# A change to a kernel

A Trainium2 kernel in Tile. Each change is traced through the code before it is run; then its result is given, and at the end why.

## The inputs

From the reference program:

~~~python
D_MODEL = 1024
BATCH = 1
SEQ = 512
DEPTH = 2
CHUNK = 64
N_MIXERS = 2
N_ATTN_LAYERS = (DEPTH + 1) // 2
N_REC_LAYERS = DEPTH // 2
N_HEADS = 16
HEAD_DIM = D_MODEL // N_HEADS
LEFT_CHUNKS = 8
BAND_CHUNKS = LEFT_CHUNKS + 1
BAND = BAND_CHUNKS * CHUNK
MAX_REL_DIST = 128
N_REL = 2 * MAX_REL_DIST + 1
NEG_INF = -1e30
D_RNN = D_MODEL
N_RG_BLOCKS = 8
RG_BLOCK = D_RNN // N_RG_BLOCKS
CONV_WIDTH = 4
RG_C = 8.0
D_FF = 4 * D_MODEL
RMS_EPS = 1e-6
kernel_name = "hybrid_chunk_attn_rglru_trunk"
_drawn_inputs = setup_inputs
def setup_inputs(seed: int = 0) -> dict:
    key = jax.random.key(seed)
    ks = jax.random.split(key, 20)
    nrm = lambda k, shape, s: jax.random.normal(k, shape, jnp.float32) * s
    x = jax.random.normal(ks[0], (BATCH, SEQ, D_MODEL), jnp.float32)
    norm_mix = 1.0 + nrm(ks[1], (DEPTH, D_MODEL), 0.05)
    norm_mlp = 1.0 + nrm(ks[2], (DEPTH, D_MODEL), 0.05)
    attn_w_qkv = nrm(ks[3], (N_ATTN_LAYERS, D_MODEL, 3 * D_MODEL), D_MODEL ** -0.5)
    attn_w_o = nrm(ks[4], (N_ATTN_LAYERS, D_MODEL, D_MODEL), D_MODEL ** -0.5)
    attn_rel_bias = nrm(ks[5], (N_ATTN_LAYERS, N_HEADS, N_REL), 0.2)
    rec_w_in = nrm(ks[6], (N_REC_LAYERS, D_MODEL, 2 * D_RNN), D_MODEL ** -0.5)
    rec_b_in = nrm(ks[7], (N_REC_LAYERS, 2 * D_RNN), 0.02)
    rec_conv_w = nrm(ks[8], (N_REC_LAYERS, CONV_WIDTH, D_RNN), CONV_WIDTH ** -0.5)
    rec_conv_b = nrm(ks[9], (N_REC_LAYERS, D_RNN), 0.02)
    rec_w_ga = nrm(ks[10], (N_REC_LAYERS, N_RG_BLOCKS, RG_BLOCK, RG_BLOCK), RG_BLOCK ** -0.5)
    rec_b_ga = nrm(ks[11], (N_REC_LAYERS, N_RG_BLOCKS, RG_BLOCK), 0.02)
    rec_w_gx = nrm(ks[12], (N_REC_LAYERS, N_RG_BLOCKS, RG_BLOCK, RG_BLOCK), RG_BLOCK ** -0.5)
    rec_b_gx = nrm(ks[13], (N_REC_LAYERS, N_RG_BLOCKS, RG_BLOCK), 0.02)
    a0 = jax.random.uniform(ks[14], (N_REC_LAYERS, D_RNN), jnp.float32, 0.81, 0.998)
    s0 = a0 ** (1.0 / RG_C)
    rec_a_param = jnp.log(s0) - jnp.log1p(-s0)
    rec_w_o = nrm(ks[15], (N_REC_LAYERS, D_RNN, D_MODEL), D_RNN ** -0.5)
    rec_b_o = nrm(ks[16], (N_REC_LAYERS, D_MODEL), 0.02)
    mlp_w1 = nrm(ks[17], (DEPTH, D_MODEL, D_FF), D_MODEL ** -0.5)
    mlp_w2 = nrm(ks[18], (DEPTH, D_FF, D_MODEL), D_FF ** -0.5)
    norm_final = 1.0 + nrm(ks[19], (D_MODEL,), 0.05)
    return {"x": x, "norm_mix": norm_mix, "norm_mlp": norm_mlp,
            "attn_w_qkv": attn_w_qkv, "attn_w_o": attn_w_o, "attn_rel_bias": attn_rel_bias,
            "rec_w_in": rec_w_in, "rec_b_in": rec_b_in, "rec_conv_w": rec_conv_w,
            "rec_conv_b": rec_conv_b, "rec_w_ga": rec_w_ga, "rec_b_ga": rec_b_ga,
            "rec_w_gx": rec_w_gx, "rec_b_gx": rec_b_gx, "rec_a_param": rec_a_param,
            "rec_w_o": rec_w_o, "rec_b_o": rec_b_o,
            "mlp_w1": mlp_w1, "mlp_w2": mlp_w2, "norm_final": norm_final}
def setup_inputs(seed=0):
    import zlib
    import numpy as np
    out = dict(_drawn_inputs(seed))
    spreads = {}
    factors = {'rec_b_ga': 34.979, 'rec_b_gx': 8.0, 'rec_b_o': 4.962}
    for name, (base, spread) in spreads.items():
        noise = np.random.default_rng([zlib.crc32(name.encode()), seed]).standard_normal(out[name].shape)
        drawn = base * np.exp(spread * noise) if base else spread * noise
        out[name] = __import__('jax').numpy.asarray(drawn.astype(out[name].dtype))
    for name, factor in factors.items():
        out[name] = (out[name] * factor).astype(out[name].dtype)
    return out
~~~

## The kernel

This version passes the check below.

~~~python
from contextlib import ExitStack
import numpy as np
import concourse.bass as bass
import concourse.tile as tile
from concourse import mybir
from concourse._compat import with_exitstack
from concourse.masks import make_identity
F32 = mybir.dt.float32
F32R = mybir.dt.float32r
AF = mybir.ActivationFunctionType
ALU = mybir.AluOpType
P = 128
T = 512
D = 1024
KT = D // P
NH = 16
HD = 64
DFF = 4096
U = 256
EPS = 1e-6
NEG = -1e30
C_MIX0, C_MLP0, C_MIX1, C_MLP1, C_FIN = 0, 8, 16, 24, 32
C_BIN, C_CW, C_CB, C_BGA, C_BGX, C_AP, C_BO = 40, 56, 88, 96, 104, 112, 120
def f(ap):
    return ap.bitcast(F32)
@with_exitstack
def trunk(ctx: ExitStack, tc: tile.TileContext, xT, cols, win, wqkv, wo, rwin, rga, rgx, rwo, w1, w2, out):
    nc = tc.nc
    V, S, G, PE = nc.vector, nc.scalar, nc.gpsimd, nc.tensor
    per = ctx.enter_context(tc.tile_pool(name="per", bufs=1))
    wraw = ctx.enter_context(tc.tile_pool(name="wraw", bufs=3))
    wsp = ctx.enter_context(tc.tile_pool(name="wsp", bufs=5))
    wk = ctx.enter_context(tc.tile_pool(name="wk", bufs=2))
    ps = ctx.enter_context(tc.tile_pool(name="ps", bufs=4, space=bass.MemoryType.PSUM))
    def mmp(name):
        return ps.tile([P, T], F32, name=name, tag="mm")
    def atp(name):
        return ps.tile([P, T], F32, name=name, tag="at")
    cst = per.tile([P, P], F32, name="cst")
    hT = [per.tile([P, T], F32, name=f"hT{k}") for k in range(KT)]
    hnH = [per.tile([P, T], F32R, name=f"hnH{k}") for k in range(KT)]
    hnL = [per.tile([P, T], F32R, name=f"hnL{k}") for k in range(KT)]
    ident = per.tile([P, P], F32, name="ident")
    ones = per.tile([P, P], F32, name="ones")
    epsb = per.tile([P, 1], F32, name="epsb")
    nc.scalar.dma_start(cst, cols)
    for k in range(KT):
        nc.sync.dma_start(hT[k], xT[k * P : (k + 1) * P, :])
    make_identity(nc, ident)
    G.memset(ones, 1.0)
    G.memset(epsb, EPS)
    plan = []
    state = {"next": 0, "ready": []}
    AHEAD = 4
    HK = 4
    def fetch():
        i = state["next"]
        state["next"] += 1
        src, r0, c0 = plan[i]
        raw = wraw.tile([P, HK, U], F32, name=f"wr{i}", tag="wr")
        H = wsp.tile([P, HK, U], F32R, name=f"wh{i}", tag="wh")
        L = wsp.tile([P, HK, U], F32R, name=f"wl{i}", tag="wl")
        nc.sync.dma_start(raw, src[r0 : r0 + HK * P, c0 : c0 + U].rearrange("(k p) c -> p k c", p=P))
        S.copy(H, raw)
        V.tensor_sub(L, raw, f(H))
        state["ready"].append((H, L))
    def want(n=2):
        while len(state["ready"]) < n + AHEAD and state["next"] < len(plan):
            fetch()
        got = [state["ready"].pop(0) for _ in range(n)]
        return (lambda k, c: got[k // HK][0][:, k % HK, c]), (lambda k, c: got[k // HK][1][:, k % HK, c])
    def add(src, r0, c0, nk):
        for h in range(0, nk, HK):
            plan.append((src, r0 + h * P, c0))
    for g in range(4):
        for part in range(3):
            add(wqkv, 0, part * D + g * U, KT)
        if g % 2 == 1:
            for u in range(4):
                add(wo, (g // 2) * 512, u * U, 4)
    def add_mlp(layer):
        a = [(w1[layer], 0, g * D + u * U, KT) for g in range(4) for u in range(4)]
        b = [(w2[layer], g * D, u * U, KT) for g in range(4) for u in range(4)]
        seq = a[:4]
        for i in range(12):
            seq += [a[4 + i], b[i]]
        for s_ in seq + b[12:]:
            add(*s_)
    add_mlp(0)
    for u in range(8):
        add(rwin, 0, u * U, KT)
    for u in range(4):
        add(rwo, 0, u * U, KT)
    add_mlp(1)
    def mm3(acc, WH, WL, XH, XL, start, stop):
        PE.matmul(acc, WH, XL, start=start, stop=False)
        PE.matmul(acc, WH, XH, start=False, stop=False)
        PE.matmul(acc, WL, XH, start=False, stop=stop)
    class Norm:
        def __init__(self, name, gain):
            self.name, self.gain, self.acc = name, gain, None
        def feed(self, k, split=True):
            if split:
                g = cst[:, self.gain + k : self.gain + k + 1]
                S.activation(hnH[k], hT[k], AF.Copy, scale=g)
                V.scalar_tensor_tensor(hnL[k], hT[k], g, f(hnH[k]), ALU.mult, ALU.subtract)
            if self.acc is None:
                self.acc = wk.tile([P, T], F32, name=f"{self.name}acc", tag="nacc")
                S.activation(self.acc, hT[k], AF.Square)
            else:
                sq = wk.tile([P, T], F32, name=f"{self.name}sq{k}", tag="nsq")
                S.activation(sq, hT[k], AF.Square)
                V.tensor_add(self.acc, self.acc, sq)
        def rstd(self):
            acc = mmp(f"{self.name}ss")
            PE.matmul(acc, ones, self.acc, start=True, stop=True)
            std = wk.tile([P, T], F32, name=f"{self.name}std", tag="nstd", bufs=1)
            S.activation(std, acc, AF.Sqrt, bias=epsb, scale=1.0 / D)
            r = wk.tile([P, T], F32, name=f"{self.name}r", tag="nr")
            V.reciprocal(r, std)
            return r
    n0 = Norm("n0", C_MIX0)
    for k in range(KT):
        n0.feed(k)
    r0 = n0.rstd()
    rt = wk.tile([P, 4], F32, name="rt", bufs=1)
    rps = mmp("rps")
    for t in range(4):
        PE.matmul(rps[:, 2 * t : 2 * t + 2], n0.acc[:, t * P : (t + 1) * P], ones[:, 0:2], start=True, stop=True)
    S.activation(rt, rps[:, 0:8:2], AF.Sqrt, bias=epsb, scale=1.0 / D)
    V.reciprocal(rt, rt)
    nm1 = Norm("nm1", C_MLP0)
    with ExitStack() as actx:
        ab = actx.enter_context(tc.tile_pool(name="ab", bufs=1))
        a2 = actx.enter_context(tc.tile_pool(name="a2", bufs=2))
        oHL = {}
        for g in range(4):
            bias = ab.tile([P, 4, T], F32, name=f"bias{g}", tag="bias")
            nc.scalar.dma_start(bias[:, :, 2 * P :], win[4 * g : 4 * g + 4].rearrange("h p j -> p h j"))
            for h in range(4):
                G.tensor_copy(bias[:, h, 0 : 2 * P], bias[:, h, 2 * P : 2 * P + 1].to_broadcast([P, 2 * P]))
            G.memset(bias[0:HD, :, T - HD :], NEG)
            q, kk = {}, {}
            WH, WL = want()
            for j in range(2):
                acc = mmp(f"q{g}{j}")
                c = slice(j * P, (j + 1) * P)
                for k in range(KT):
                    mm3(acc, WH(k, c), WL(k, c), hnH[k], hnL[k], k == 0, k == KT - 1)
                tmp = a2.tile([P, T], F32, name=f"tq{g}{j}", tag="tmp")
                V.scalar_tensor_tensor(tmp, acc, HD**-0.5, r0, ALU.mult, ALU.mult)
                for hh in range(2):
                    own = slice(hh * HD, (hh + 1) * HD)
                    oth = slice((1 - hh) * HD, (2 - hh) * HD)
                    qt_ = ab.tile([P, T], F32R, name=f"q{g}{j}{hh}", tag=f"q{hh}", bufs=2)
                    S.copy(qt_[own], tmp[own])
                    V.tensor_sub(qt_[oth], tmp[own], f(qt_[own]))
                    q[j, hh] = qt_
            WH, WL = want()
            for j in range(2):
                acc = mmp(f"k{g}{j}")
                c = slice(j * P, (j + 1) * P)
                for k in range(KT):
                    mm3(acc, WH(k, c), WL(k, c), hnH[k], hnL[k], k == 0, k == KT - 1)
                tmp = a2.tile([P, T], F32, name=f"tk{g}{j}", tag="tmp")
                V.tensor_mul(tmp, acc, r0)
                for hh in range(2):
                    own = slice(hh * HD, (hh + 1) * HD)
                    oth = slice((1 - hh) * HD, (2 - hh) * HD)
                    kh = ab.tile([P, T], F32R, name=f"kh{g}{j}{hh}", tag=f"kh{hh}", bufs=2)
                    kl = ab.tile([P, T], F32R, name=f"kl{g}{j}{hh}", tag=f"kl{hh}", bufs=2)
                    S.copy(kh[own], tmp[own])
                    V.tensor_copy(kh[oth], tmp[own])
                    V.tensor_sub(kl[own], tmp[own], f(kh[own]))
                    V.tensor_copy(kl[oth], f(kl[own]))
                    kk[j, hh] = (kh, kl)
            WH, WL = want()
            vt = ab.tile([P, 4, 2, 4, HD], F32R, name=f"v{g}", tag="v", bufs=2)
            for t in range(4):
                acc = mmp(f"v{g}{t}")
                ts_ = slice(t * P, (t + 1) * P)
                for k in range(KT):
                    mm3(acc[:, :U], hnH[k][:, ts_], hnL[k][:, ts_], WH(k, slice(0, U)), WL(k, slice(0, U)), k == 0, k == KT - 1)
                av = acc[:, :U].rearrange("p (j h d) -> p j h d", j=2, h=2)
                for hh in range(2):
                    S.activation(vt[:, t, :, 3 * hh, :], av[:, :, hh, :], AF.Copy, scale=rt[:, t : t + 1])
                    V.scalar_tensor_tensor(
                        vt[:, t, :, 1 + hh, :], av[:, :, hh, :], rt[:, t : t + 1],
                        f(vt[:, t, :, 3 * hh, :]), ALU.mult, ALU.subtract,
                    )
            seg = [0, P, 3 * P, 6 * P]
            for j in range(2):
                o = a2.tile([P, T], F32, name=f"o{g}{j}", tag="o", bufs=1)
                for hh in range(2):
                    nm = f"{g}{j}{hh}"
                    kh, kl = kk[j, hh]
                    s0, s1, s2 = atp(f"s0{nm}"), atp(f"s1{nm}"), atp(f"s2{nm}")
                    sc = [s0[:, 0:P], s0[:, P : 3 * P], s1[:, : 3 * P], s2]
                    pt = a2.tile([P, 10 * P], F32, name=f"p{nm}", tag="p")
                    mx = a2.tile([P, 4], F32, name=f"mx{nm}", tag="mx")
                    sm = a2.tile([P, 4], F32, name=f"sm{nm}", tag="sm")
                    for t in range(4):
                        n = (t + 1) * P
                        PE.matmul(sc[t], q[j, hh][:, t * P : n], kl[:, :n], start=True, stop=False)
                        PE.matmul(sc[t], q[j, hh][:, t * P : n], kh[:, :n], start=False, stop=True)
                        V.tensor_tensor_reduce(
                            out=pt[:, seg[t] : seg[t] + n], in0=sc[t], in1=bias[:, 2 * j + hh, T - n :],
                            scale=1.0, scalar=-3.0e38, op0=ALU.add, op1=ALU.max, accum_out=mx[:, t : t + 1],
                        )
                    V.tensor_scalar(mx, mx, -1.0, None, ALU.mult)
                    for t in range(4):
                        n = (t + 1) * P
                        S.activation(
                            pt[:, seg[t] : seg[t] + n], pt[:, seg[t] : seg[t] + n], AF.Exp,
                            bias=mx[:, t : t + 1], accum_out=sm[:, t : t + 1],
                        )
                    V.reciprocal(sm, sm)
                    for t in range(4):
                        n = (t + 1) * P
                        V.tensor_scalar(pt[:, seg[t] : seg[t] + n], pt[:, seg[t] : seg[t] + n], sm[:, t : t + 1], None, ALU.mult)
                    x0, x1, x2 = atp(f"x0{nm}"), atp(f"x1{nm}"), atp(f"x2{nm}")
                    dst = {}
                    for t in range(4):
                        dst[0, t] = (x0, t * P)
                        if t >= 1:
                            dst[1, t] = (x1, (t - 1) * P)
                        if t >= 2:
                            dst[2, t] = (x2, (t - 2) * P)
                    dst[3, 3] = (x1, 3 * P)
                    for kt in range(4):
                        for t in range(kt, 4):
                            b, c = dst[kt, t]
                            PE.transpose(b[:, c : c + P], pt[:, seg[t] + kt * P : seg[t] + (kt + 1) * P], ident)
                    pH = a2.tile([P, 10 * P], F32R, name=f"pH{nm}", tag="pH")
                    pL = a2.tile([P, 10 * P], F32R, name=f"pL{nm}", tag="pL")
                    for b, c, n in ((x0, 0, T), (x1, T, T), (x2, 2 * T, 2 * P)):
                        S.copy(pH[:, c : c + n], b[:, :n])
                        V.tensor_sub(pL[:, c : c + n], b[:, :n], f(pH[:, c : c + n]))
                    pseg = [(0, 512), (512, 384), (1024, 256), (896, 128)]
                    oa = mmp(f"oa{nm}")
                    for kt in range(4):
                        c, n = pseg[kt]
                        vv = vt[:, kt, j, 2 * hh : 2 * hh + 2, :].rearrange("p s d -> p (s d)")
                        PE.matmul(oa[:, T - n :], vv, pL[:, c : c + n], start=kt == 0, stop=False)
                        PE.matmul(oa[:, T - n :], vv, pH[:, c : c + n], start=False, stop=kt == 3)
                    own = slice(hh * HD, (hh + 1) * HD)
                    oth = slice((1 - hh) * HD, (2 - hh) * HD)
                    ax = a2.tile([P, T], F32, name=f"ax{nm}", tag="ax", bufs=1)
                    S.copy(ax[own], oa[oth])
                    V.tensor_add(o[own], oa[own], ax[own])
                oH = ab.tile([P, T], F32R, name=f"oH{g}{j}", tag="oH", bufs=4)
                oL = ab.tile([P, T], F32R, name=f"oL{g}{j}", tag="oL", bufs=4)
                S.copy(oH, o)
                V.tensor_sub(oL, o, f(oH))
                oHL[2 * g + j] = (oH, oL)
            if g % 2 == 1:
                for u in range(4):
                    WH, WL = want(1)
                    for i in range(2):
                        m = 2 * u + i
                        acc = mmp(f"wo{g}{m}")
                        c = slice(i * P, (i + 1) * P)
                        for k in range(4):
                            oH, oL = oHL[4 * (g // 2) + k]
                            mm3(acc, WH(k, c), WL(k, c), oH, oL, k == 0, k == 3)
                        V.tensor_add(hT[m], acc, hT[m])
                        if g == 3:
                            nm1.feed(m)
    def mlp(ly, norm, nxt):
        r = norm.rstd()
        with tc.tile_pool(name=f"z{ly}", bufs=2) as zp:
            z = {}
            def up(g, u):
                WH, WL = want()
                for i in range(2):
                    fi = 2 * u + i
                    acc = mmp(f"u{ly}{g}{fi}")
                    c = slice(i * P, (i + 1) * P)
                    for k in range(KT):
                        mm3(acc, WH(k, c), WL(k, c), hnH[k], hnL[k], k == 0, k == KT - 1)
                    t1 = zp.tile([P, T], F32, name=f"t1{ly}{g}{fi}", tag="t1")
                    V.scalar_tensor_tensor(t1, acc, 0.0, r, ALU.max, ALU.mult)
                    t2 = zp.tile([P, T], F32, name=f"t2{ly}{g}{fi}", tag="t2")
                    S.activation(t2, t1, AF.Square)
                    zH = zp.tile([P, T], F32R, name=f"zH{ly}{g}{fi}", tag=f"zH{fi}")
                    zL = zp.tile([P, T], F32R, name=f"zL{ly}{g}{fi}", tag=f"zL{fi}")
                    V.tensor_copy(zH, t2)
                    V.tensor_sub(zL, t2, f(zH))
                    z[g, fi] = (zH, zL)
            def down(g, u):
                WH, WL = want()
                for i in range(2):
                    m = 2 * u + i
                    acc = mmp(f"d{ly}{g}{m}")
                    c = slice(i * P, (i + 1) * P)
                    for k in range(KT):
                        zH, zL = z[g, k]
                        mm3(acc, WH(k, c), WL(k, c), zH, zL, k == 0, k == KT - 1)
                    V.tensor_add(hT[m], acc, hT[m])
                    if g == 3:
                        nxt(m)
            for u in range(4):
                up(0, u)
            for g in range(3):
                for u in range(4):
                    up(g + 1, u)
                    down(g, u)
            for u in range(4):
                down(3, u)
    n1 = Norm("n1", C_MIX1)
    mlp(0, nm1, n1.feed)
    nm2 = Norm("nm2", C_MLP1)
    rr = n1.rstd()
    with ExitStack() as rctx:
        rb = rctx.enter_context(tc.tile_pool(name="rb", bufs=1))
        r2 = rctx.enter_context(tc.tile_pool(name="r2", bufs=2))
        ap = cst[:, C_AP : C_AP + KT]
        e = rb.tile([P, KT], F32, name="spe")
        ng = rb.tile([P, KT], F32, name="spn")
        zz = rb.tile([P, KT], F32, name="spz")
        z2 = rb.tile([P, KT], F32, name="spz2")
        sp4 = rb.tile([P, KT], F32, name="sp4")
        V.tensor_scalar(ng, ap, -1.0, None, ALU.mult)
        V.tensor_tensor(e, ap, ng, ALU.max)
        S.activation(e, e, AF.Exp, scale=-1.0)
        V.tensor_scalar(zz, e, 2.0, None, ALU.add)
        V.reciprocal(zz, zz)
        V.tensor_mul(zz, zz, e)
        V.tensor_mul(z2, zz, zz)
        V.tensor_scalar(sp4, z2, 1.0 / 17.0, 1.0 / 15.0, ALU.mult, ALU.add)
        for c in (13.0, 11.0, 9.0, 7.0, 5.0, 3.0, 1.0):
            V.tensor_mul(sp4, sp4, z2)
            V.tensor_scalar(sp4, sp4, 1.0 / c, None, ALU.add)
        V.tensor_mul(sp4, sp4, zz)
        V.tensor_scalar(ng, ng, 0.0, 4.0, ALU.max, ALU.mult)
        V.scalar_tensor_tensor(sp4, sp4, 8.0, ng, ALU.mult, ALU.add)
        t2s, ixc, hs = {}, {}, {}
        for u in range(4):
            graw = r2.tile([P, 2, 2, P], F32, name=f"graw{u}", tag="graw", bufs=1)
            gH = r2.tile([P, 2, 2, P], F32R, name=f"gH{u}", tag="gH")
            gL = r2.tile([P, 2, 2, P], F32R, name=f"gL{u}", tag="gL")
            for n, src in enumerate((rga, rgx)):
                nc.scalar.dma_start(graw[:, n], src[2 * u : 2 * u + 2].rearrange("n c e -> c n e"))
            S.copy(gH, graw)
            V.tensor_sub(gL, graw, f(gH))
            WH, WL = want()
            for i in range(2):
                c = 2 * u + i
                acc = mmp(f"xb{c}")
                cc = slice(i * P, (i + 1) * P)
                for k in range(KT):
                    mm3(acc, WH(k, cc), WL(k, cc), hnH[k], hnL[k], k == 0, k == KT - 1)
                xp = r2.tile([P, T + 4], F32, name=f"xp{c}", tag="xp")
                V.tensor_mul(xp[:, 3 : T + 3], acc, rr)
                G.memset(xp[:, 0:3], 0.0)
                S.activation(xp[:, 3 : T + 3], xp[:, 3 : T + 3], AF.Identity, bias=cst[:, C_BIN + c : C_BIN + c + 1])
                xc = r2.tile([P, T], F32, name=f"xc{c}", tag="xc")
                S.activation(
                    xc, xp[:, 0:T], AF.Identity, bias=cst[:, C_CB + c : C_CB + c + 1], scale=cst[:, C_CW + c : C_CW + c + 1]
                )
                for tap in range(1, 4):
                    w = cst[:, C_CW + 8 * tap + c : C_CW + 8 * tap + c + 1]
                    V.scalar_tensor_tensor(xc, xp[:, tap : tap + T], w, xc, ALU.mult, ALU.add)
                xcH = r2.tile([P, T], F32R, name=f"xcH{c}", tag="xcH")
                xcL = r2.tile([P, T], F32R, name=f"xcL{c}", tag="xcL")
                S.copy(xcH, xc)
                V.tensor_sub(xcL, xc, f(xcH))
                ga, gx = atp(f"ga{c}"), atp(f"gx{c}")
                mm3(ga, gH[:, 0, i], gL[:, 0, i], xcH, xcL, True, True)
                mm3(gx, gH[:, 1, i], gL[:, 1, i], xcH, xcL, True, True)
                t2 = rb.tile([P, T], F32, name=f"rt2{c}")
                ig = rb.tile([P, T], F32, name=f"ig{c}")
                S.activation(t2, ga, AF.Sigmoid, bias=cst[:, C_BGA + c : C_BGA + c + 1])
                S.activation(ig, gx, AF.Sigmoid, bias=cst[:, C_BGX + c : C_BGX + c + 1])
                S.activation(t2, t2, AF.Tanh, scale=sp4[:, c : c + 1])
                V.scalar_tensor_tensor(ig, ig, 2.0, xc, ALU.mult, ALU.mult)
                t2s[c], ixc[c] = t2, ig
        for c in range(KT):
            t2 = t2s[c]
            qv = r2.tile([P, T], F32, name=f"qv{c}", tag="qv", bufs=1)
            V.tensor_scalar(qv, t2, 1.0, None, ALU.add)
            V.reciprocal(qv, qv)
            sq = r2.tile([P, T], F32, name=f"sqt{c}", tag="sqt", bufs=1)
            S.activation(sq, t2, AF.Sqrt)
            V.scalar_tensor_tensor(t2, t2, 1.0, qv, ALU.subtract, ALU.mult, reverse0=True)
            G.tensor_mul(sq, sq, qv)
            G.tensor_mul(ixc[c], sq, ixc[c])
            V.tensor_tensor_scan(ixc[c], t2, ixc[c], 0.0, ALU.mult, ALU.add)
            hs[c] = ixc[c]
        gHs, gLs = {}, {}
        for u in range(4):
            WH, WL = want()
            for i in range(2):
                c = 2 * u + i
                acc = mmp(f"yb{c}")
                cc = slice(i * P, (i + 1) * P)
                for k in range(KT):
                    mm3(acc, WH(k, cc), WL(k, cc), hnH[k], hnL[k], k == 0, k == KT - 1)
                y = r2.tile([P, T], F32, name=f"y{c}", tag="xc")
                V.tensor_mul(y, acc, rr)
                S.activation(y, y, AF.Gelu_apprx_tanh, bias=cst[:, C_BIN + KT + c : C_BIN + KT + c + 1])
                V.tensor_mul(y, y, hs[c])
                gHs[c] = rb.tile([P, T], F32R, name=f"gdH{c}")
                gLs[c] = rb.tile([P, T], F32R, name=f"gdL{c}")
                S.copy(gHs[c], y)
                V.tensor_sub(gLs[c], y, f(gHs[c]))
        for u in range(4):
            WH, WL = want()
            for i in range(2):
                m = 2 * u + i
                acc = mmp(f"ro{m}")
                cc = slice(i * P, (i + 1) * P)
                for k in range(KT):
                    mm3(acc, WH(k, cc), WL(k, cc), gHs[k], gLs[k], k == 0, k == KT - 1)
                V.scalar_tensor_tensor(hT[m], acc, cst[:, C_BO + m : C_BO + m + 1], hT[m], ALU.add, ALU.add)
                nm2.feed(m)
    nf = Norm("nf", C_FIN)
    mlp(1, nm2, lambda m: nf.feed(m, split=False))
    rf = nf.rstd()
    fin = ctx.enter_context(tc.tile_pool(name="fin", bufs=4))
    for k in range(KT):
        ot = fin.tile([P, T], F32, name=f"ot{k}", tag="ot")
        V.scalar_tensor_tensor(ot, hT[k], cst[:, C_FIN + k : C_FIN + k + 1], rf, ALU.mult, ALU.mult)
        nc.sync.dma_start(out[k * P : (k + 1) * P, :], ot)
def kernel(**inputs):
    import concourse.bacc as _bacc
    from concourse.bass_utils import run_bass_kernel_spmd as _run
    a = {k: np.asarray(v) for k, v in inputs.items()}
    def col(v):
        return v.reshape(-1, P).T
    cols = np.concatenate(
        [col(a["norm_mix"][0]), col(a["norm_mlp"][0]), col(a["norm_mix"][1]), col(a["norm_mlp"][1]),
         col(a["norm_final"]), col(a["rec_b_in"][0]), col(a["rec_conv_w"][0]), col(a["rec_conv_b"][0]),
         col(a["rec_b_ga"][0]), col(a["rec_b_gx"][0]), col(a["rec_a_param"][0]), col(a["rec_b_o"][0])],
        axis=1,
    )
    rel = np.clip(P + np.arange(P)[:, None] - np.arange(2 * P)[None, :], -P, P) + P
    win = a["attn_rel_bias"][0][:, rel]
    arrs = {
        "xT": a["x"][0].T, "cols": cols, "win": win, "wqkv": a["attn_w_qkv"][0], "wo": a["attn_w_o"][0],
        "rwin": a["rec_w_in"][0], "rga": a["rec_w_ga"][0], "rgx": a["rec_w_gx"][0], "rwo": a["rec_w_o"][0],
        "w1": a["mlp_w1"], "w2": a["mlp_w2"],
    }
    nc = _bacc.Bacc("TRN2", target_bir_lowering=False, num_devices=1, dynamic_dma_scratch_size=1024)
    arrays, args = {}, []
    for name, v in arrs.items():
        v = np.ascontiguousarray(v)
        arrays[f"in_{name}"] = v
        args.append(nc.dram_tensor(f"in_{name}", v.shape, mybir.dt.from_np(v.dtype), kind="ExternalInput").ap())
    args.append(nc.dram_tensor("out_0", (D, T), F32, kind="ExternalOutput").ap())
    with tile.TileContext(nc) as tc:
        trunk(tc, *args)
    r = _run(nc, [arrays], core_ids=[0])
    return np.ascontiguousarray(r.results[0]["out_0"].T)[None]
~~~

## The check

Each version is built for the chip and then run in the instruction-level simulator with its race detector on. The run must end, and the outputs must be finite and agree with the reference within bounds. A version can fail by a data race, a semaphore race, a deadlock, NaN or inf, wrong values, a read of memory that it has not written, or a refusal by the build. The simulator fills memory that was never written with NaN and refuses most reads of bytes that still belong to an earlier tile. Tile gives a tile its slot at its first write; tiles of one tag take their slots in the order in which the code first writes them, while other ready work may be reordered; a deadlock over slots is found when the kernel is built.

## Change 1, to the kernel above

~~~diff
--- before.py
+++ after.py
@@ -19,6 +19,7 @@
 U = 256
 EPS = 1e-6
 NEG = -1e30
+FILL = 2.8
 C_MIX0, C_MLP0, C_MIX1, C_MLP1, C_FIN = 0, 8, 16, 24, 32
 C_BIN, C_CW, C_CB, C_BGA, C_BGX, C_AP, C_BO = 40, 56, 88, 96, 104, 112, 120
 def f(ap):
@@ -52,32 +53,45 @@
     plan = []
     state = {"next": 0, "ready": []}
     AHEAD = 4
-    HK = 4
     def fetch():
         i = state["next"]
         state["next"] += 1
-        src, r0, c0 = plan[i]
-        raw = wraw.tile([P, HK, U], F32, name=f"wr{i}", tag="wr")
-        H = wsp.tile([P, HK, U], F32R, name=f"wh{i}", tag="wh")
-        L = wsp.tile([P, HK, U], F32R, name=f"wl{i}", tag="wl")
-        nc.sync.dma_start(raw, src[r0 : r0 + HK * P, c0 : c0 + U].rearrange("(k p) c -> p k c", p=P))
+        nk, srcs = plan[i]
+        raw = wraw.tile([P, 1024], F32, name=f"wr{i}", tag="wr")
+        H = wsp.tile([P, 1024], F32R, name=f"wh{i}", tag="wh")
+        L = wsp.tile([P, 1024], F32R, name=f"wl{i}", tag="wl")
+        rv = raw.rearrange("p (k c) -> p k c", k=nk)
+        c0 = 0
+        for src in srcs:
+            n = src.shape[1]
+            nc.sync.dma_start(rv[:, :, c0 : c0 + n], src.rearrange("(k p) c -> p k c", p=P))
+            c0 += n
         S.copy(H, raw)
         V.tensor_sub(L, raw, f(H))
-        state["ready"].append((H, L))
-    def want(n=2):
+        state["ready"].append((nk, H.rearrange("p (k c) -> p k c", k=nk), L.rearrange("p (k c) -> p k c", k=nk)))
+    def want(n):
         while len(state["ready"]) < n + AHEAD and state["next"] < len(plan):
             fetch()
         got = [state["ready"].pop(0) for _ in range(n)]
-        return (lambda k, c: got[k // HK][0][:, k % HK, c]), (lambda k, c: got[k // HK][1][:, k % HK, c])
+        nk = got[0][0]
+        return (lambda k, c: got[k // nk][1][:, k % nk, c]), (lambda k, c: got[k // nk][2][:, k % nk, c])
     def add(src, r0, c0, nk):
-        for h in range(0, nk, HK):
-            plan.append((src, r0 + h * P, c0))
-    for g in range(4):
-        for part in range(3):
-            add(wqkv, 0, part * D + g * U, KT)
-        if g % 2 == 1:
-            for u in range(4):
-                add(wo, (g // 2) * 512, u * U, 4)
+        for h in range(0, nk, 4):
+            plan.append((4, [src[r0 + h * P : r0 + (h + 4) * P, c0 : c0 + U]]))
+    def add_qk(p):
+        for part in range(2):
+            plan.append((KT, [wqkv[:, part * D + p * P : part * D + (p + 1) * P]]))
+    def add_v(g):
+        add(wqkv, 0, 2 * D + g * U, KT)
+    def add_wo(r):
+        for u in range(2):
+            plan.append((2, [wo[r * P : (r + 2) * P, u * T : (u + 1) * T]]))
+    for k in range(0, KT, 2):
+        plan.append((2, [wqkv[k * P : (k + 2) * P, part * D : part * D + U] for part in range(2)]))
+    add_v(0), add_qk(2), add_qk(3), add_v(1), add_qk(4), add_v(2), add_qk(5)
+    for u in range(4):
+        add(wo, 0, u * U, 4)
+    add_qk(6), add_v(3), add_qk(7), add_wo(4), add_wo(6)
     def add_mlp(layer):
         a = [(w1[layer], 0, g * D + u * U, KT) for g in range(4) for u in range(4)]
         b = [(w2[layer], g * D, u * U, KT) for g in range(4) for u in range(4)]
@@ -112,7 +126,7 @@
                 S.activation(sq, hT[k], AF.Square)
                 V.tensor_add(self.acc, self.acc, sq)
         def rstd(self):
-            acc = mmp(f"{self.name}ss")
+            acc = atp(f"{self.name}ss")
             PE.matmul(acc, ones, self.acc, start=True, stop=True)
             std = wk.tile([P, T], F32, name=f"{self.name}std", tag="nstd", bufs=1)
             S.activation(std, acc, AF.Sqrt, bias=epsb, scale=1.0 / D)
@@ -122,162 +136,224 @@
     n0 = Norm("n0", C_MIX0)
     for k in range(KT):
         n0.feed(k)
-    r0 = n0.rstd()
-    rt = wk.tile([P, 4], F32, name="rt", bufs=1)
-    rps = mmp("rps")
-    for t in range(4):
-        PE.matmul(rps[:, 2 * t : 2 * t + 2], n0.acc[:, t * P : (t + 1) * P], ones[:, 0:2], start=True, stop=True)
-    S.activation(rt, rps[:, 0:8:2], AF.Sqrt, bias=epsb, scale=1.0 / D)
-    V.reciprocal(rt, rt)
     nm1 = Norm("nm1", C_MLP0)
     with ExitStack() as actx:
         ab = actx.enter_context(tc.tile_pool(name="ab", bufs=1))
         a2 = actx.enter_context(tc.tile_pool(name="a2", bufs=2))
-        oHL = {}
-        for g in range(4):
-            bias = ab.tile([P, 4, T], F32, name=f"bias{g}", tag="bias")
-            nc.scalar.dma_start(bias[:, :, 2 * P :], win[4 * g : 4 * g + 4].rearrange("h p j -> p h j"))
+        q, kk, vt, biases, oHL, oT = {}, {}, {}, {}, {}, {}
+        HALF = (slice(0, HD), slice(HD, P))
+        def bias_of(g):
+            b = ab.tile([P, 4, T], F32, name=f"bias{g}", tag="bias")
+            nc.sync.dma_start(b[:, :, 2 * P :], win[4 * g : 4 * g + 4].rearrange("h p j -> p h j"))
             for h in range(4):
-                G.tensor_copy(bias[:, h, 0 : 2 * P], bias[:, h, 2 * P : 2 * P + 1].to_broadcast([P, 2 * P]))
-            G.memset(bias[0:HD, :, T - HD :], NEG)
-            q, kk = {}, {}
-            WH, WL = want()
-            for j in range(2):
-                acc = mmp(f"q{g}{j}")
-                c = slice(j * P, (j + 1) * P)
-                for k in range(KT):
-                    mm3(acc, WH(k, c), WL(k, c), hnH[k], hnL[k], k == 0, k == KT - 1)
-                tmp = a2.tile([P, T], F32, name=f"tq{g}{j}", tag="tmp")
-                V.scalar_tensor_tensor(tmp, acc, HD**-0.5, r0, ALU.mult, ALU.mult)
-                for hh in range(2):
-                    own = slice(hh * HD, (hh + 1) * HD)
-                    oth = slice((1 - hh) * HD, (2 - hh) * HD)
-                    qt_ = ab.tile([P, T], F32R, name=f"q{g}{j}{hh}", tag=f"q{hh}", bufs=2)
-                    S.copy(qt_[own], tmp[own])
-                    V.tensor_sub(qt_[oth], tmp[own], f(qt_[own]))
-                    q[j, hh] = qt_
-            WH, WL = want()
-            for j in range(2):
-                acc = mmp(f"k{g}{j}")
-                c = slice(j * P, (j + 1) * P)
-                for k in range(KT):
-                    mm3(acc, WH(k, c), WL(k, c), hnH[k], hnL[k], k == 0, k == KT - 1)
-                tmp = a2.tile([P, T], F32, name=f"tk{g}{j}", tag="tmp")
-                V.tensor_mul(tmp, acc, r0)
-                for hh in range(2):
-                    own = slice(hh * HD, (hh + 1) * HD)
-                    oth = slice((1 - hh) * HD, (2 - hh) * HD)
-                    kh = ab.tile([P, T], F32R, name=f"kh{g}{j}{hh}", tag=f"kh{hh}", bufs=2)
-                    kl = ab.tile([P, T], F32R, name=f"kl{g}{j}{hh}", tag=f"kl{hh}", bufs=2)
-                    S.copy(kh[own], tmp[own])
-                    V.tensor_copy(kh[oth], tmp[own])
-                    V.tensor_sub(kl[own], tmp[own], f(kh[own]))
-                    V.tensor_copy(kl[oth], f(kl[own]))
-                    kk[j, hh] = (kh, kl)
-            WH, WL = want()
-            vt = ab.tile([P, 4, 2, 4, HD], F32R, name=f"v{g}", tag="v", bufs=2)
+                G.tensor_copy(b[:, h, 0 : 2 * P], b[:, h, 2 * P : 2 * P + 1].to_broadcast([P, 2 * P]))
+            G.memset(b[0:HD, :, T - HD :], NEG)
+            biases[g] = b
+        def q_out(p, acc):
+            tmp = a2.tile([P, T], F32, name=f"tq{p}", tag="tmp")
+            V.scalar_tensor_tensor(tmp, acc, HD**-0.5, r0, ALU.mult, ALU.mult)
+            for hh in range(2):
+                own, oth = HALF[hh], HALF[1 - hh]
+                t_ = ab.tile([P, T], F32R, name=f"q{p}{hh}", tag=f"q{hh}", bufs=2)
+                S.copy(t_[own], tmp[own])
+                V.tensor_sub(t_[oth], tmp[own], f(t_[own]))
+                q[2 * p + hh] = t_
+        def k_out(p, acc):
+            tmp = a2.tile([P, T], F32, name=f"tk{p}", tag="tmp")
+            V.tensor_mul(tmp, acc, r0)
+            for hh in range(2):
+                own, oth = HALF[hh], HALF[1 - hh]
+                kh = ab.tile([P, T], F32R, name=f"kh{p}{hh}", tag=f"kh{hh}", bufs=2)
+                kl = ab.tile([P, T], F32R, name=f"kl{p}{hh}", tag=f"kl{hh}", bufs=2)
+                S.copy(kh[own], tmp[own])
+                V.tensor_sub(kl[own], tmp[own], f(kh[own]))
+                nc.sync.dma_start(f(kh[oth]), f(kh[own]))
+                nc.sync.dma_start(f(kl[oth]), f(kl[own]))
+                kk[2 * p + hh] = (kh, kl)
+        def qk_steps(p, out_):
+            WH, WL = want(1)
+            acc = mmp(f"qk{p}{out_.__name__}")
+            c = slice(0, P)
+            for k in range(KT):
+                mm3(acc, WH(k, c), WL(k, c), hnH[k], hnL[k], k == 0, k == KT - 1)
+                yield 0.64
+            out_(p, acc)
+        def v_steps(g, psum):
+            WH, WL = want(2)
+            v = ab.tile([P, 4, 2, 4, HD], F32R, name=f"v{g}", tag="v", bufs=2)
+            vt[g] = v
+            c = slice(0, U)
             for t in range(4):
-                acc = mmp(f"v{g}{t}")
+                acc = psum(f"v{g}{t}")
                 ts_ = slice(t * P, (t + 1) * P)
                 for k in range(KT):
-                    mm3(acc[:, :U], hnH[k][:, ts_], hnL[k][:, ts_], WH(k, slice(0, U)), WL(k, slice(0, U)), k == 0, k == KT - 1)
+                    mm3(acc[:, :U], hnH[k][:, ts_], hnL[k][:, ts_], WH(k, c), WL(k, c), k == 0, k == KT - 1)
+                    yield 0.32
                 av = acc[:, :U].rearrange("p (j h d) -> p j h d", j=2, h=2)
                 for hh in range(2):
-                    S.activation(vt[:, t, :, 3 * hh, :], av[:, :, hh, :], AF.Copy, scale=rt[:, t : t + 1])
+                    S.activation(v[:, t, :, 3 * hh, :], av[:, :, hh, :], AF.Copy, scale=rt[:, t : t + 1])
                     V.scalar_tensor_tensor(
-                        vt[:, t, :, 1 + hh, :], av[:, :, hh, :], rt[:, t : t + 1],
-                        f(vt[:, t, :, 3 * hh, :]), ALU.mult, ALU.subtract,
+                        v[:, t, :, 1 + hh, :], av[:, :, hh, :], rt[:, t : t + 1],
+                        f(v[:, t, :, 3 * hh, :]), ALU.mult, ALU.subtract,
                     )
-            seg = [0, P, 3 * P, 6 * P]
-            for j in range(2):
-                o = a2.tile([P, T], F32, name=f"o{g}{j}", tag="o", bufs=1)
-                for hh in range(2):
-                    nm = f"{g}{j}{hh}"
-                    kh, kl = kk[j, hh]
-                    s0, s1, s2 = atp(f"s0{nm}"), atp(f"s1{nm}"), atp(f"s2{nm}")
-                    sc = [s0[:, 0:P], s0[:, P : 3 * P], s1[:, : 3 * P], s2]
-                    pt = a2.tile([P, 10 * P], F32, name=f"p{nm}", tag="p")
-                    mx = a2.tile([P, 4], F32, name=f"mx{nm}", tag="mx")
-                    sm = a2.tile([P, 4], F32, name=f"sm{nm}", tag="sm")
-                    for t in range(4):
-                        n = (t + 1) * P
-                        PE.matmul(sc[t], q[j, hh][:, t * P : n], kl[:, :n], start=True, stop=False)
-                        PE.matmul(sc[t], q[j, hh][:, t * P : n], kh[:, :n], start=False, stop=True)
-                        V.tensor_tensor_reduce(
-                            out=pt[:, seg[t] : seg[t] + n], in0=sc[t], in1=bias[:, 2 * j + hh, T - n :],
-                            scale=1.0, scalar=-3.0e38, op0=ALU.add, op1=ALU.max, accum_out=mx[:, t : t + 1],
-                        )
-                    V.tensor_scalar(mx, mx, -1.0, None, ALU.mult)
-                    for t in range(4):
-                        n = (t + 1) * P
-                        S.activation(
-                            pt[:, seg[t] : seg[t] + n], pt[:, seg[t] : seg[t] + n], AF.Exp,
-                            bias=mx[:, t : t + 1], accum_out=sm[:, t : t + 1],
-                        )
-                    V.reciprocal(sm, sm)
-                    for t in range(4):
-                        n = (t + 1) * P
-                        V.tensor_scalar(pt[:, seg[t] : seg[t] + n], pt[:, seg[t] : seg[t] + n], sm[:, t : t + 1], None, ALU.mult)
-                    x0, x1, x2 = atp(f"x0{nm}"), atp(f"x1{nm}"), atp(f"x2{nm}")
-                    dst = {}
-                    for t in range(4):
-                        dst[0, t] = (x0, t * P)
-                        if t >= 1:
-                            dst[1, t] = (x1, (t - 1) * P)
-                        if t >= 2:
-                            dst[2, t] = (x2, (t - 2) * P)
-                    dst[3, 3] = (x1, 3 * P)
-                    for kt in range(4):
-                        for t in range(kt, 4):
-                            b, c = dst[kt, t]
-                            PE.transpose(b[:, c : c + P], pt[:, seg[t] + kt * P : seg[t] + (kt + 1) * P], ident)
-                    pH = a2.tile([P, 10 * P], F32R, name=f"pH{nm}", tag="pH")
-                    pL = a2.tile([P, 10 * P], F32R, name=f"pL{nm}", tag="pL")
-                    for b, c, n in ((x0, 0, T), (x1, T, T), (x2, 2 * T, 2 * P)):
-                        S.copy(pH[:, c : c + n], b[:, :n])
-                        V.tensor_sub(pL[:, c : c + n], b[:, :n], f(pH[:, c : c + n]))
-                    pseg = [(0, 512), (512, 384), (1024, 256), (896, 128)]
-                    oa = mmp(f"oa{nm}")
-                    for kt in range(4):
-                        c, n = pseg[kt]
-                        vv = vt[:, kt, j, 2 * hh : 2 * hh + 2, :].rearrange("p s d -> p (s d)")
-                        PE.matmul(oa[:, T - n :], vv, pL[:, c : c + n], start=kt == 0, stop=False)
-                        PE.matmul(oa[:, T - n :], vv, pH[:, c : c + n], start=False, stop=kt == 3)
-                    own = slice(hh * HD, (hh + 1) * HD)
-                    oth = slice((1 - hh) * HD, (2 - hh) * HD)
-                    ax = a2.tile([P, T], F32, name=f"ax{nm}", tag="ax", bufs=1)
-                    S.copy(ax[own], oa[oth])
-                    V.tensor_add(o[own], oa[own], ax[own])
-                oH = ab.tile([P, T], F32R, name=f"oH{g}{j}", tag="oH", bufs=4)
-                oL = ab.tile([P, T], F32R, name=f"oL{g}{j}", tag="oL", bufs=4)
-                S.copy(oH, o)
-                V.tensor_sub(oL, o, f(oH))
-                oHL[2 * g + j] = (oH, oL)
-            if g % 2 == 1:
-                for u in range(4):
-                    WH, WL = want(1)
-                    for i in range(2):
-                        m = 2 * u + i
-                        acc = mmp(f"wo{g}{m}")
-                        c = slice(i * P, (i + 1) * P)
-                        for k in range(4):
-                            oH, oL = oHL[4 * (g // 2) + k]
-                            mm3(acc, WH(k, c), WL(k, c), oH, oL, k == 0, k == 3)
-                        V.tensor_add(hT[m], acc, hT[m])
-                        if g == 3:
-                            nm1.feed(m)
+        def wo_steps(pairs, ncols, last):
+            for u in range(D // ncols):
+                WH, WL = want(1)
+                for i in range(ncols // P):
+                    m = u * (ncols // P) + i
+                    acc = mmp(f"wo{pairs[0]}{m}")
+                    c = slice(i * P, (i + 1) * P)
+                    for n, p in enumerate(pairs):
+                        mm3(acc, WH(n, c), WL(n, c), *oHL[p], n == 0, n == len(pairs) - 1)
+                        yield 0.64
+                    V.tensor_add(hT[m], acc, hT[m])
+                    if last:
+                        nm1.feed(m)
+        seg = [0, P, 3 * P, 6 * P]
+        pseg = [(0, 512), (512, 384), (1024, 256), (896, 128)]
+        pts, pHL = {}, {}
+        def score(h):
+            kh, kl = kk[h]
+            s0, s1, s2 = atp(f"s0{h}"), atp(f"s1{h}"), atp(f"s2{h}")
+            sc = [s0[:, 0:P], s0[:, P : 3 * P], s1[:, : 3 * P], s2]
+            pt = a2.tile([P, 10 * P], F32, name=f"p{h}", tag="p")
+            mx = a2.tile([P, 4], F32, name=f"mx{h}", tag="mx")
+            sm = a2.tile([P, 4], F32, name=f"sm{h}", tag="sm")
+            b = biases[h // 4]
+            for t in range(4):
+                n = (t + 1) * P
+                PE.matmul(sc[t], q[h][:, t * P : n], kl[:, :n], start=True, stop=False)
+                PE.matmul(sc[t], q[h][:, t * P : n], kh[:, :n], start=False, stop=True)
+                V.tensor_tensor_reduce(
+                    out=pt[:, seg[t] : seg[t] + n], in0=sc[t], in1=b[:, h % 4, T - n :],
+                    scale=1.0, scalar=-3.0e38, op0=ALU.add, op1=ALU.max, accum_out=mx[:, t : t + 1],
+                )
+            V.tensor_scalar(mx, mx, -1.0, None, ALU.mult)
+            for t in range(4):
+                n = (t + 1) * P
+                S.activation(
+                    pt[:, seg[t] : seg[t] + n], pt[:, seg[t] : seg[t] + n], AF.Exp,
+                    bias=mx[:, t : t + 1], accum_out=sm[:, t : t + 1],
+                )
+            V.reciprocal(sm, sm)
+            for t in range(4):
+                n = (t + 1) * P
+                V.tensor_scalar(pt[:, seg[t] : seg[t] + n], pt[:, seg[t] : seg[t] + n], sm[:, t : t + 1], None, ALU.mult)
+            pts[h] = pt
+        def turn(h):
+            pt = pts.pop(h)
+            x0, x1, x2 = atp(f"x0{h}"), atp(f"x1{h}"), atp(f"x2{h}")
+            dst = {(0, t): (x0, t * P) for t in range(4)}
+            dst.update({(1, t): (x1, (t - 1) * P) for t in range(1, 4)})
+            dst.update({(2, t): (x2, (t - 2) * P) for t in range(2, 4)})
+            dst[3, 3] = (x1, 3 * P)
+            for kt in (0, 1, 3, 2):
+                for t in range(kt, 4):
+                    b, c = dst[kt, t]
+                    PE.transpose(b[:, c : c + P], pt[:, seg[t] + kt * P : seg[t] + (kt + 1) * P], ident)
+            pH = a2.tile([P, 10 * P], F32R, name=f"pH{h}", tag="pH")
+            pL = a2.tile([P, 10 * P], F32R, name=f"pL{h}", tag="pL")
+            for b, c, n in ((x0, 0, T), (x1, T, T), (x2, 2 * T, 2 * P)):
+                S.copy(pH[:, c : c + n], b[:, :n])
+                V.tensor_sub(pL[:, c : c + n], b[:, :n], f(pH[:, c : c + n]))
+            pHL[h] = (pH, pL)
+        def weigh(h):
+            pH, pL = pHL.pop(h)
+            p, hh = h // 2, h % 2
+            oa = mmp(f"oa{h}")
+            for kt in range(4):
+                c, n = pseg[kt]
+                vv = vt[p // 2][:, kt, p % 2, 2 * hh : 2 * hh + 2, :].rearrange("p s d -> p (s d)")
+                PE.matmul(oa[:, T - n :], vv, pL[:, c : c + n], start=kt == 0, stop=False)
+                PE.matmul(oa[:, T - n :], vv, pH[:, c : c + n], start=False, stop=kt == 3)
+            own, oth = HALF[hh], HALF[1 - hh]
+            if hh == 0:
+                oT[p] = a2.tile([P, T], F32, name=f"o{p}", tag="o", bufs=1)
+            ax = a2.tile([P, T], F32, name=f"ax{h}", tag="ax", bufs=1)
+            S.copy(ax[own], oa[oth])
+            V.tensor_add(oT[p][own], oa[own], ax[own])
+            if hh == 1:
+                oH = ab.tile([P, T], F32R, name=f"oH{p}", tag="oH", bufs=4)
+                oL = ab.tile([P, T], F32R, name=f"oL{p}", tag="oL", bufs=4)
+                S.copy(oH, oT[p])
+                V.tensor_sub(oL, oT[p], f(oH))
+                oHL[p] = (oH, oL)
+        accs = [mmp(f"qk0{i}") for i in range(4)]
+        for k in range(KT):
+            if k % 2 == 0:
+                WH, WL = want(1)
+            for i in range(4):
+                c = slice(i * P, (i + 1) * P)
+                mm3(accs[i], WH(k % 2, c), WL(k % 2, c), hnH[k], hnL[k], k == 0, k == KT - 1)
+        r0 = n0.rstd()
+        rt = wk.tile([P, 4], F32, name="rt", bufs=1)
+        rps = atp("rps")
+        for t in range(4):
+            PE.matmul(rps[:, 2 * t : 2 * t + 2], n0.acc[:, t * P : (t + 1) * P], ones[:, 0:2], start=True, stop=True)
+        S.activation(rt, rps[:, 0:8:2], AF.Sqrt, bias=epsb, scale=1.0 / D)
+        V.reciprocal(rt, rt)
+        bias_of(0)
+        for i in range(2):
+            q_out(i, accs[i])
+            k_out(i, accs[2 + i])
+        def qk(p):
+            return [(f"q{p}", qk_steps(p, q_out), ("s", 2 * p - 3)), (f"k{p}", qk_steps(p, k_out), ("s", 2 * p - 3))]
+        def vv_(g):
+            return [(f"v{g}", v_steps(g, mmp), ("w", 4 * g - 5))]
+        def wo_(name, pairs, ncols, last):
+            return [(name, wo_steps(pairs, ncols, last), ("w", 2 * pairs[-1] + 1))]
+        queue = vv_(0) + qk(2) + qk(3) + vv_(1) + qk(4) + vv_(2) + qk(5)
+        queue += wo_("woA", (0, 1, 2, 3), U, False) + qk(6) + vv_(3) + qk(7)
+        queue += wo_("woB", (4, 5), T, False) + wo_("woC", (6, 7), T, True)
+        at = {"s": -1, "w": -1}
+        credit = [0.0]
+        def step():
+            try:
+                credit[0] -= next(queue[0][1])
+            except StopIteration:
+                queue.pop(0)
+        def fill(us):
+            credit[0] = min(credit[0], 1.0) + us
+            while credit[0] > 0 and queue and at[queue[0][2][0]] >= queue[0][2][1]:
+                step()
+        def need(name):
+            while any(name == item[0] for item in queue):
+                step()
+        for i in range(NH + 2):
+            if i < NH:
+                if i % 4 == 0 and i > 0:
+                    bias_of(i // 4)
+                if i >= 4:
+                    need(f"k{i // 2}")
+                score(i)
+                at["s"] = i
+            fill(FILL)
+            if 0 <= i - 1 < NH:
+                turn(i - 1)
+            fill(FILL)
+            if 0 <= i - 2 < NH:
+                if i == 11:
+                    need("woA")
+                need(f"v{(i - 2) // 4}")
+                weigh(i - 2)
+                at["w"] = i - 2
+            fill(FILL)
+        need("woC")
     def mlp(ly, norm, nxt):
-        r = norm.rstd()
+        r = None
         with tc.tile_pool(name=f"z{ly}", bufs=2) as zp:
             z = {}
             def up(g, u):
-                WH, WL = want()
+                nonlocal r
+                WH, WL = want(2)
                 for i in range(2):
                     fi = 2 * u + i
                     acc = mmp(f"u{ly}{g}{fi}")
                     c = slice(i * P, (i + 1) * P)
                     for k in range(KT):
                         mm3(acc, WH(k, c), WL(k, c), hnH[k], hnL[k], k == 0, k == KT - 1)
+                    if r is None:
+                        r = norm.rstd()
                     t1 = zp.tile([P, T], F32, name=f"t1{ly}{g}{fi}", tag="t1")
                     V.scalar_tensor_tensor(t1, acc, 0.0, r, ALU.max, ALU.mult)
                     t2 = zp.tile([P, T], F32, name=f"t2{ly}{g}{fi}", tag="t2")
@@ -288,7 +364,7 @@
                     V.tensor_sub(zL, t2, f(zH))
                     z[g, fi] = (zH, zL)
             def down(g, u):
-                WH, WL = want()
+                WH, WL = want(2)
                 for i in range(2):
                     m = 2 * u + i
                     acc = mmp(f"d{ly}{g}{m}")
@@ -310,7 +386,7 @@
     n1 = Norm("n1", C_MIX1)
     mlp(0, nm1, n1.feed)
     nm2 = Norm("nm2", C_MLP1)
-    rr = n1.rstd()
+    rr = None
     with ExitStack() as rctx:
         rb = rctx.enter_context(tc.tile_pool(name="rb", bufs=1))
         r2 = rctx.enter_context(tc.tile_pool(name="r2", bufs=2))
@@ -343,7 +419,7 @@
                 nc.scalar.dma_start(graw[:, n], src[2 * u : 2 * u + 2].rearrange("n c e -> c n e"))
             S.copy(gH, graw)
             V.tensor_sub(gL, graw, f(gH))
-            WH, WL = want()
+            WH, WL = want(2)
             for i in range(2):
                 c = 2 * u + i
                 acc = mmp(f"xb{c}")
@@ -351,6 +427,8 @@
                 for k in range(KT):
                     mm3(acc, WH(k, cc), WL(k, cc), hnH[k], hnL[k], k == 0, k == KT - 1)
                 xp = r2.tile([P, T + 4], F32, name=f"xp{c}", tag="xp")
+                if rr is None:
+                    rr = n1.rstd()
                 V.tensor_mul(xp[:, 3 : T + 3], acc, rr)
                 G.memset(xp[:, 0:3], 0.0)
                 S.activation(xp[:, 3 : T + 3], xp[:, 3 : T + 3], AF.Identity, bias=cst[:, C_BIN + c : C_BIN + c + 1])
@@ -389,7 +467,7 @@
             hs[c] = ixc[c]
         gHs, gLs = {}, {}
         for u in range(4):
-            WH, WL = want()
+            WH, WL = want(2)
             for i in range(2):
                 c = 2 * u + i
                 acc = mmp(f"yb{c}")
@@ -405,7 +483,7 @@
                 S.copy(gHs[c], y)
                 V.tensor_sub(gLs[c], y, f(gHs[c]))
         for u in range(4):
-            WH, WL = want()
+            WH, WL = want(2)
             for i in range(2):
                 m = 2 * u + i
                 acc = mmp(f"ro{m}")
~~~

### Trace

1. The hunks, in order.
 - `FILL` added, `HK` dropped. `fetch` makes [P,1024] tiles (tags `wr`, `wh`, `wl`) and reads them through views "p (k c)". `want(n)` has no default and takes `nk` from the entry.
 - The plan is rebuilt: four fused q/k entries, `add_qk`, `add_v`, `add_wo`.
 - `rstd` moves from PSUM tag `mm` to `at`.
 - Attention becomes functions and generators. The upper or lower half of `kh`/`kl` is now filled by DMA, and the bias DMA moves to the sync queue. `turn` runs kt in the order 0,1,3,2.
 - In `mlp` and the recurrent block, `rstd` comes after the first matmuls. `want(2)` is explicit.

2. Fused loads. Entry 0 is `(2, [wqkv[0:256, 0:256], wqkv[0:256, 1024:1280]])`. `rv` is [P,2,512], and the two DMAs fill columns 0:256 and 256:512, so all 1024 words of `raw` are written before `S.copy(H, raw)`. At k=0 and 1, `WH(k % 2, c)` reads block 0 or 1; at k=7 it reads block 1 of entry 3, rows 896..1023. Columns i=0,1 are q pairs 0,1 and i=2,3 are k pairs 0,1, matching `q_out(i, accs[i])` and `k_out(i, accs[2 + i])`.

3. Other entries. `add_qk(p)` has nk=8 and [1024,128], hence 8*128=1024 words. `add` gives 4*256. `add_wo(4)` gives rows 512..1023 split as two pairs per call and 2*512 words. With nk=4 and `want(2)`, k=5 selects `got[1]`, block 1, as the former `HK` did. Every view fills the tile exactly.

4. Does the plan order equal the order of consumption? The plan holds fused x4, v0, q2, k2, q3, k3, v1, q4, k4, v2, q5, k5, four for `woA`, q6, k6, v3, q7, k7, two for `woB`, two for `woC`. `queue` lists the same names, and `step` only ever advances `queue[0]`, so no later generator can call `want` early. Closed.

5. Weight slots. The four `want(1)` calls fetch up to index 7, leaving 4 ready. v0 then fetches 8 and 9 and pops 4 and 5. Tile 9 needs the fifth-older slot, that of 4, which is free after v0's t=3 matmuls. Those matmuls need tiles 4, 5, `hnH` and `hnL`; their accumulators are evacuated using `rt`. No consumer of tile 9 precedes that. The blocked copy is not ready, so other ScalarE work is scheduled ahead of it, and no cycle forms.

6. PSUM. `accs` takes all four `mm` slots. Would `n0.rstd()` then wait for a slot that only `q_out` and `k_out` (which need `r0`) free? No: `acc = atp(...)` and `rps = atp("rps")` use the other four banks. Total is 8 banks. Later one generator accumulator stays open while `weigh` takes `oa`. A q accumulator lasts 8*0.64=5.12 units against fills of 2.8, so it spans few calls. Its remaining matmuls never need an `oa` slot.

7. q and kh slots, two per `hh`. Pair 2 replaces pair 0, last read by score(1). The gate is `2 * p - 3` = 1. Can `need` bypass a gate wrongly? Before score(4), s=3, and q2,k2 want 1. Before score(8), s=7, and q4 wants 5. Before score(14), s=13, and q7 wants 11. `need("v1")` at i=6 also drains q3,k3, wanting 3 with s=6. All replaced readers precede the write in program order.

8. v slots, two. v2 replaces v0, read by weigh(0..3); the gate is w>=3. `need("k5")` at i=10 would drain whatever of it is left, with w=7. v3 is gated at 7; the need at i=14 finds w=11. `weigh(2)` at i=4 uses v0, drained by i=2. Closed.

9. oH/oL, four slots. Pair 4 is written in weigh(9), at i=11, over pair 0. `if i == 11: need("woA")` stands before it, and woA reads pairs 0..3, complete after weigh(7) at i=9. woB waits for w>=11 and woC for w>=15; the final `need("woC")` drains whatever of them is left. For woC, `oHL[6]` and `oHL[7]` exist, as w=15 is reached at i=17.

10. Other rotation. `p` has two slots: score(i) replaces i-2, whose `turn` ran in iteration i-1. `pH`/`pL`: turn(i-1) replaces i-3, consumed by weigh(i-3) in iteration i-1. `o` with one slot is read into oH/oL by the odd head before the next even head writes. `bias_of(i // 4)` at i=4 follows score(3), and score(4) comes after it. At `at`, score writes s0,s1,s2 and frees them by reduces; `turn` writes x0,x1,x2 first in that same order under kt 0,1,3,2.

11. The half copy: `nc.sync.dma_start(f(kh[oth]), f(kh[own]))`. Values: `own` already holds the rounded high part, so both halves agree with the old `V.tensor_copy(kh[oth], tmp[own])`. Legality: the Trainium skill's DMA page says a float32r destination always casts, and a cast is SWDGE only. Both sides are bitcast to F32, so no cast occurs on the HWDGE sync queue. The source partitions 0..63 and destination 64..127 (the reverse for hh=1) are disjoint, with partitions in dim 0 of each. Order comes from tracking on the same tile: the DMA reads after `S.copy`/`V.tensor_sub`, and the score matmuls wait for it. The matmul then reads as float32r bytes that a float32 DMA wrote. The Trainium skill does not say whether a build check wants every producer to name that type; this stays open as a risk.

12. Moved reads. `q_out` uses `r0` and `v_steps` uses `rt`; both are assigned before the first call. `nonlocal r` in `up` binds `r = None`, filled after the first accumulator and before `t1`. `rr` is set before `V.tensor_mul(xp..., acc, rr)` at c=0 and lives on for the y branch. `nr` has two slots, and r0's last use is `k_out(7)`, so reuse is sound. `nacc` has two: n1.acc replaces n0.acc, read long before.

13. hT and hnH. woA and woB only add to `hT`; `n0` has already consumed it. `nm1.feed(m)` runs only in woC, after q7,k7 in order, so hnH is not overwritten under a later reader. The projections sum pairs 0-3, 4-5, 6-7, the complete product.

14. Space: each pool keeps its tags, counts and byte sizes, so no growth. Score heads map as `h % 4`, and values as `vt[p // 2]`, `p % 2`, equal to the old g,j,hh.

15. Weighing. No order, slot or index fault emerged. The riskiest access is the float32 DMA into the float32r `kh`/`kl` halves; the bitcasts on both sides close the cast question, and same-tile tracking closes the ordering. A refusal by the builder remains the likeliest alternative, then a slot deadlock around the sixth weight tile. The forecast is a pass.

Verdict before the run: it passes the check (chance of passing: 79 in 100).

### Result

The version passed the check.

## Why change 1 passed

A near version deadlocked:

~~~text
DeadlockException: Deadlock detected!
Tile oH4_1953 (needed by I-1955, InstTensorCopy from kernel.py::277) is waiting for a slot of tag 'oH' of pool 'ab' (bufs=4); all of that tag's slots are held by oH0_843, oH1_1151, oH2_1398, oH3_1706.
Tile o5_2103 (needed by I-2106, InstTensorTensor from kernel.py::273) is waiting for a slot of tag 'o' of pool 'a2' (bufs=1); all of that tag's slots are held by o4_1816.
Tile ax11_2258 (needed by I-2259, InstTensorCopy from kernel.py::272) is waiting for a slot of tag 'ax' of pool 'a2' (bufs=1); all of that tag's slots are held by ax10_2104.
[cut]
~~~

From that version to this one (the hunks that bear on the fault; one other is left out):

~~~diff
--- before.py
+++ after.py
@@ -79,17 +79,18 @@
         for h in range(0, nk, 4):
             plan.append((4, [src[r0 + h * P : r0 + (h + 4) * P, c0 : c0 + U]]))
+    def add_qk(p):
+        for part in range(2):
+            plan.append((KT, [wqkv[:, part * D + p * P : part * D + (p + 1) * P]]))
+    def add_v(g):
+        add(wqkv, 0, 2 * D + g * U, KT)
+    def add_wo(r):
+        for u in range(2):
+            plan.append((2, [wo[r * P : (r + 2) * P, u * T : (u + 1) * T]]))
     for k in range(0, KT, 2):
         plan.append((2, [wqkv[k * P : (k + 2) * P, part * D : part * D + U] for part in range(2)]))
-    add(wqkv, 0, 2 * D, KT)
-    for g in range(1, 4):
-        for p in (2 * g, 2 * g + 1):
-            for part in range(2):
-                plan.append((KT, [wqkv[:, part * D + p * P : part * D + (p + 1) * P]]))
-        add(wqkv, 0, 2 * D + g * U, KT)
+    add_v(0), add_qk(2), add_qk(3), add_v(1), add_qk(4), add_v(2), add_qk(5)
     for u in range(4):
         add(wo, 0, u * U, 4)
-    for r in (4, 6):
-        for u in range(2):
-            plan.append((2, [wo[r * P : (r + 2) * P, u * T : (u + 1) * T]]))
+    add_qk(6), add_v(3), add_qk(7), add_wo(4), add_wo(6)
     def add_mlp(layer):
         a = [(w1[layer], 0, g * D + u * U, KT) for g in range(4) for u in range(4)]
@@ -296,11 +297,14 @@
             q_out(i, accs[i])
             k_out(i, accs[2 + i])
-        queue = [("v0", v_steps(0, atp))]
-        for g in range(1, 4):
-            for p in (2 * g, 2 * g + 1):
-                queue += [(f"q{p}", qk_steps(p, q_out)), (f"k{p}", qk_steps(p, k_out))]
-            queue.append((f"v{g}", v_steps(g, mmp)))
-        queue += [("woA", wo_steps((0, 1, 2, 3), U, False)), ("woB", wo_steps((4, 5), T, False)), ("woC", wo_steps((6, 7), T, True))]
-        done = set()
+        def qk(p):
+            return [(f"q{p}", qk_steps(p, q_out), ("s", 2 * p - 3)), (f"k{p}", qk_steps(p, k_out), ("s", 2 * p - 3))]
+        def vv_(g):
+            return [(f"v{g}", v_steps(g, mmp), ("w", 4 * g - 5))]
+        def wo_(name, pairs, ncols, last):
+            return [(name, wo_steps(pairs, ncols, last), ("w", 2 * pairs[-1] + 1))]
+        queue = vv_(0) + qk(2) + qk(3) + vv_(1) + qk(4) + vv_(2) + qk(5)
+        queue += wo_("woA", (0, 1, 2, 3), U, False) + qk(6) + vv_(3) + qk(7)
+        queue += wo_("woB", (4, 5), T, False) + wo_("woC", (6, 7), T, True)
+        at = {"s": -1, "w": -1}
         credit = [0.0]
         def step():
@@ -308,15 +312,13 @@
                 credit[0] -= next(queue[0][1])
             except StopIteration:
-                done.add(queue.pop(0)[0])
-        def fill(us, stop=None):
-            credit[0] += us
-            while credit[0] > 0 and queue and queue[0][0] != stop:
+                queue.pop(0)
+        def fill(us):
+            credit[0] = min(credit[0], 1.0) + us
+            while credit[0] > 0 and queue and at[queue[0][2][0]] >= queue[0][2][1]:
                 step()
         def need(name):
-            while name not in done:
+            while any(name == item[0] for item in queue):
                 step()
-        need("v0")
         for i in range(NH + 2):
-            hold = "woC" if i >= NH - 1 else None
             if i < NH:
                 if i % 4 == 0 and i > 0:
@@ -325,12 +327,16 @@
                     need(f"k{i // 2}")
                 score(i)
-            fill(FILL, "woC")
+                at["s"] = i
+            fill(FILL)
             if 0 <= i - 1 < NH:
                 turn(i - 1)
-            fill(FILL, "woC")
+            fill(FILL)
             if 0 <= i - 2 < NH:
+                if i == 11:
+                    need("woA")
                 need(f"v{(i - 2) // 4}")
                 weigh(i - 2)
-            fill(FILL, "woC")
+                at["w"] = i - 2
+            fill(FILL)
         need("woC")
     def mlp(ly, norm, nxt):
~~~

The easiest place to break is tag `oH`/`oL`, four slots. Pair 4 is written in `weigh(9)`, at i=11, and must reuse pair 0's slot, whose last readers are the woA matmuls. The safe order in the code is that those readers stand before that write. `if i == 11: need("woA")` enforces this; the new queue also puts woA before q6, gated at w>=7, and `plan` follows the same order.

The near version queued woA after v3, with no such `need`. The work ahead of it is 12*5.12 + 4*10.24 = 102.4 units, v0 included, because `need("v0")` debits the same credit. Fills before `weigh(9)` number 35, giving 98 at `FILL = 2.8` (the near version's own value is not printed), and no `need` by then reaches woA. At 2.8 or less, then, woA had not begun. The message agrees: `oH4` waits on `oH0` to `oH3`. `o5` waits for `o4`, which the stuck `oH4` copy reads, and `ax11` waits for `ax10`, whose reader writes `o5`. Likely the undrained `oa` tiles then keep woA's later `mm` accumulators from a slot; the cut message does not show it. To finish woA from the budget alone, the fills would have to reach about 102.4 + 20.48 = 122.88.

On a chip. No chip run of this version is shown, and a pass in the simulator leaves that open.

The trace in hindsight. Step 9 decided it: it names the `oH` slots, `weigh(9)` at i=11 and the `need("woA")` line. Its gates 7, 11 and 15 recount correctly.

Step 7 is false in "`need("v1")` at i=6 also drains q3,k3, wanting 3 with s=6": `need(f"k{i // 2}")` drains any remainder before `score(6)`, with s=5. The gate of 3 still holds. Step 3 is false in "`add_wo(4)` gives rows 512..1023": that call gives rows 512..767, and `add_wo(6)` gives 768..1023; the word count stands.

Step 15 placed the deadlock risk "around the sixth weight tile"; the near version's message names `oH`. The pass settles, for the checker, the open doubt of step 11 about float32 DMA writes read as float32r, and the weight-slot doubt of step 5. Step 5's reordering argument was partly a guess.

To carry over. When work is interleaved from a queue by a time budget, find for each rotating tag the write that reuses the oldest slot, and check that a forced drain or gate, not the budget, puts before it all readers of the old tile that would otherwise wait for work behind it.
